# Moving the low-half split of the retention gate weights to an accumulating Pool-queue DMA, with a refit of the planner's DMA model and more keep-warm matmuls

A Trainium2 kernel in Tile, reviewed for correctness before it was run.

## The reference

~~~python
import jax, jax.numpy as jnp
from jax import lax
import numpy as np
D_MODEL = 1024
BATCH = 1
SEQ = 256
DEPTH = 2
GRID_W = 64
CTX_LEN = 256
EPS = 1e-6
ROPE_BASE = 10000.0
N_MOD = 9
D_FF = 2816
RET_HEADS = 8
RET_QK_DIM = 64
RET_V_DIM = 128
RET_CHUNK = 128
RET_QK_WIDTH = RET_HEADS * RET_QK_DIM
RET_V_WIDTH = RET_HEADS * RET_V_DIM
RET_SCALE = RET_QK_DIM ** -0.5
MLA_HEADS = 8
MLA_Q_RANK = 384
MLA_KV_RANK = 256
MLA_NOPE_DIM = 64
MLA_ROPE_DIM = 32
MLA_V_DIM = 64
MLA_QK_DIM = MLA_NOPE_DIM + MLA_ROPE_DIM
MLA_OUT_WIDTH = MLA_HEADS * MLA_V_DIM
MLA_SCALE = MLA_QK_DIM ** -0.5
Q_BLOCK = 128
IN_PARTS = (
    ("ret_q", RET_QK_WIDTH),
    ("ret_k", RET_QK_WIDTH),
    ("ret_v", RET_V_WIDTH),
    ("ret_g", RET_V_WIDTH),
    ("mla_dq", MLA_Q_RANK),
    ("mla_dkv", MLA_KV_RANK),
    ("mla_kr", MLA_ROPE_DIM),
    ("gate_ret", D_MODEL),
    ("gate_mla", D_MODEL),
)
IN_WIDTH = 2 * RET_QK_WIDTH + 2 * RET_V_WIDTH + MLA_Q_RANK + MLA_KV_RANK + MLA_ROPE_DIM + 2 * D_MODEL
ALL_PARTS = ("ret_q", "ret_k", "ret_v", "ret_g", "mla_dq", "mla_dkv", "mla_kr", "gate_ret", "gate_mla")
CTX_KV_PARTS = ("ret_k", "ret_v", "mla_dkv", "mla_kr")
kernel_name = "hybrid_retention_mla_macaron_dit"
def rmsnorm(x, gain=None):
    xf = x.astype(jnp.float32)
    y = xf * lax.rsqrt(jnp.mean(xf * xf, axis=-1, keepdims=True) + EPS)
    if gain is not None:
        y = y * gain.astype(jnp.float32)
    return y.astype(x.dtype)
def modulate(h, shift, scale):
    return h * (1.0 + scale) + shift
def swiglu(h, w1, w3, w2):
    return (jax.nn.silu(h @ w1) * (h @ w3)) @ w2
def heads(t, dim):
    return t.reshape(t.shape[0], t.shape[1], -1, dim)
def flip(t):
    return jnp.flip(t, axis=1)
def axial_rope_tables(length, n_freq):
    rows = length // GRID_W
    row = jnp.repeat(jnp.arange(rows, dtype=jnp.float32), GRID_W)
    col = jnp.tile(jnp.arange(GRID_W, dtype=jnp.float32), rows)
    inv_freq = jnp.power(ROPE_BASE, -jnp.arange(n_freq, dtype=jnp.float32) / n_freq)
    ang_r = row[:, None] * inv_freq[None, :]
    ang_c = col[:, None] * inv_freq[None, :]
    return (jnp.cos(ang_r), jnp.sin(ang_r), jnp.cos(ang_c), jnp.sin(ang_c))
def _rotate(x, cos, sin):
    n = cos.shape[-1]
    x1, x2 = x[..., :n], x[..., n:]
    cos = cos[:, None, :]
    sin = sin[:, None, :]
    return jnp.concatenate([x1 * cos - x2 * sin, x2 * cos + x1 * sin], axis=-1)
def axial_rope(x, tables):
    cos_r, sin_r, cos_c, sin_c = tables
    half = x.shape[-1] // 2
    xf = x.astype(jnp.float32)
    out = jnp.concatenate([_rotate(xf[..., :half], cos_r, sin_r),
                           _rotate(xf[..., half:], cos_c, sin_c)], axis=-1)
    return out.astype(x.dtype)
def in_projection(h, w_in, names):
    offsets = {}
    start = 0
    for name, width in IN_PARTS:
        offsets[name] = (start, width)
        start += width
    w = jnp.concatenate([w_in[:, offsets[n][0]:offsets[n][0] + offsets[n][1]] for n in names], axis=1)
    y = h @ w
    out = {}
    pos = 0
    for n in names:
        width = offsets[n][1]
        out[n] = y[..., pos:pos + width]
        pos += width
    return out
def retention_chunkwise(q, k, v, log_g, state0):
    B, L, H, dk = q.shape
    dv = v.shape[-1]
    C = RET_CHUNK
    N = L // C
    q = q.astype(jnp.float32).reshape(B, N, C, H, dk)
    k = k.astype(jnp.float32).reshape(B, N, C, H, dk)
    v = v.astype(jnp.float32).reshape(B, N, C, H, dv)
    idx = jnp.arange(C, dtype=jnp.float32)
    diff = idx[:, None] - idx[None, :]
    decay_intra = jnp.where(diff >= 0, jnp.exp(log_g[:, None, None] * jnp.maximum(diff, 0.0)), 0.0)
    scores = jnp.einsum('bnihd,bnjhd->bnhij', q, k) * decay_intra
    o_intra = jnp.einsum('bnhij,bnjhe->bnihe', scores, v)
    k_dec = k * jnp.exp(log_g[None, :] * (C - 1.0 - idx)[:, None])[:, :, None]
    kv_chunk = jnp.einsum('bnjhd,bnjhe->nbhde', k_dec, v)
    chunk_decay = jnp.exp(log_g * C)[None, :, None, None]
    def step(state, kv_n):
        return chunk_decay * state + kv_n, state
    final_state, state_prev = lax.scan(step, state0, kv_chunk)
    q_dec = q * jnp.exp(log_g[None, :] * (idx + 1.0)[:, None])[:, :, None]
    o_cross = jnp.einsum('bnihd,nbhde->bnihe', q_dec, state_prev)
    return (o_intra + o_cross).reshape(B, L, H, dv), final_state
def decayed_state(k, v, log_g):
    L = k.shape[1]
    pos = jnp.arange(L, dtype=jnp.float32)
    w = jnp.exp(log_g[None, :] * (L - 1.0 - pos)[:, None])
    return jnp.einsum('blhd,lh,blhe->bhde', k.astype(jnp.float32), w, v.astype(jnp.float32))
def retention_output(o, g_raw, ret_gn, w_ret_out):
    B, L = o.shape[0], o.shape[1]
    mu = jnp.mean(o, axis=-1, keepdims=True)
    var = jnp.mean(jnp.square(o - mu), axis=-1, keepdims=True)
    n = ((o - mu) * lax.rsqrt(var + EPS)).reshape(B, L, RET_V_WIDTH) * ret_gn.astype(jnp.float32)
    return (jax.nn.silu(g_raw) * n.astype(g_raw.dtype)) @ w_ret_out
def ret_qk(t, rope):
    t = heads(t, RET_QK_DIM)
    return t if rope is None else axial_rope(t, rope)
def mla_queries(dq, q_norm, w_uq, rope):
    q = heads(rmsnorm(dq, q_norm) @ w_uq, MLA_QK_DIM)
    if rope is None:
        return q
    return jnp.concatenate([q[..., :MLA_NOPE_DIM], axial_rope(q[..., MLA_NOPE_DIM:], rope)], axis=-1)
def mla_keys_values(dkv, kr, kv_norm, w_ukv, rope):
    kv = heads(rmsnorm(dkv, kv_norm) @ w_ukv, MLA_NOPE_DIM + MLA_V_DIM)
    k_nope, v = kv[..., :MLA_NOPE_DIM], kv[..., MLA_NOPE_DIM:]
    k_rope = kr[:, :, None, :]
    if rope is not None:
        k_rope = axial_rope(k_rope, rope)
    k_rope = jnp.broadcast_to(k_rope, k_nope.shape[:-1] + (MLA_ROPE_DIM,))
    return jnp.concatenate([k_nope, k_rope], axis=-1), v
def softmax_attend(q, k, v):
    s = jnp.einsum('bqhd,bkhd->bhqk', q, k).astype(jnp.float32) * MLA_SCALE
    p = jax.nn.softmax(s, axis=-1).astype(v.dtype)
    return jnp.einsum('bhqk,bkhe->bqhe', p, v)
def blocked_attend(q, k, v):
    B, L, H, d = q.shape
    qb = q.reshape(B, L // Q_BLOCK, Q_BLOCK, H, d).transpose(1, 0, 2, 3, 4)
    o = lax.map(lambda blk: softmax_attend(blk, k, v), qb)
    return o.transpose(1, 0, 2, 3, 4).reshape(B, L, H, v.shape[-1])
def merge(ret_b, mla_b, gate_ret, gate_mla, w_o):
    return (jax.nn.sigmoid(gate_ret) * ret_b + jax.nn.sigmoid(gate_mla) * mla_b) @ w_o
def token_mixer(h_lat, h_ctx, w_in, ret_decay_fwd, ret_decay_bwd, ret_gn,
                mla_q_norm, mla_kv_norm, w_uq, w_ukv, w_ret_out, w_mla_out, w_o,
                ret_rope, mla_rope, need_ctx_out):
    B, L = h_lat.shape[0], h_lat.shape[1]
    log_g_f = -jnp.exp(ret_decay_fwd.astype(jnp.float32))
    log_g_b = -jnp.exp(ret_decay_bwd.astype(jnp.float32))
    pl = in_projection(h_lat, w_in, ALL_PARTS)
    pc = in_projection(h_ctx, w_in, ALL_PARTS if need_ctx_out else CTX_KV_PARTS)
    kc = ret_qk(pc["ret_k"], None) * RET_SCALE
    vc = heads(pc["ret_v"], RET_V_DIM)
    if need_ctx_out:
        zero_state = jnp.zeros((B, RET_HEADS, RET_QK_DIM, RET_V_DIM), jnp.float32)
        qc = ret_qk(pc["ret_q"], None)
        oc_f, sc_f = retention_chunkwise(qc, kc, vc, log_g_f, zero_state)
        oc_b, sc_b = retention_chunkwise(flip(qc), flip(kc), flip(vc), log_g_b, zero_state)
        ret_c = retention_output(oc_f + flip(oc_b), pc["ret_g"], ret_gn, w_ret_out)
    else:
        sc_f = decayed_state(kc, vc, log_g_f)
        sc_b = decayed_state(flip(kc), flip(vc), log_g_b)
    ql = ret_qk(pl["ret_q"], ret_rope)
    kl = ret_qk(pl["ret_k"], ret_rope) * RET_SCALE
    vl = heads(pl["ret_v"], RET_V_DIM)
    ol_f, _ = retention_chunkwise(ql, kl, vl, log_g_f, sc_f)
    ol_b, _ = retention_chunkwise(flip(ql), flip(kl), flip(vl), log_g_b, sc_b)
    ret_l = retention_output(ol_f + flip(ol_b), pl["ret_g"], ret_gn, w_ret_out)
    kc_m, vc_m = mla_keys_values(pc["mla_dkv"], pc["mla_kr"], mla_kv_norm, w_ukv, None)
    ql_m = mla_queries(pl["mla_dq"], mla_q_norm, w_uq, mla_rope)
    kl_m, vl_m = mla_keys_values(pl["mla_dkv"], pl["mla_kr"], mla_kv_norm, w_ukv, mla_rope)
    k_all = jnp.concatenate([kl_m, kc_m], axis=1)
    v_all = jnp.concatenate([vl_m, vc_m], axis=1)
    mla_l = blocked_attend(ql_m, k_all, v_all).reshape(B, L, MLA_OUT_WIDTH) @ w_mla_out
    out_lat = merge(ret_l, mla_l, pl["gate_ret"], pl["gate_mla"], w_o)
    if not need_ctx_out:
        return out_lat, None
    qc_m = mla_queries(pc["mla_dq"], mla_q_norm, w_uq, None)
    mla_c = softmax_attend(qc_m, kc_m, vc_m).reshape(B, h_ctx.shape[1], MLA_OUT_WIDTH) @ w_mla_out
    out_ctx = merge(ret_c, mla_c, pc["gate_ret"], pc["gate_mla"], w_o)
    return out_lat, out_ctx
def setup_inputs(seed: int = 0) -> dict:
    key = jax.random.key(seed)
    ks = jax.random.split(key, 32)
    f32 = jnp.float32
    def nrm(k, shape, scale):
        return jax.random.normal(k, shape, f32) * scale
    base_decay = jnp.log(-jnp.log1p(-jnp.power(2.0, -5.0 - jnp.arange(RET_HEADS, dtype=f32))))
    return {
        "x": nrm(ks[0], (BATCH, SEQ, D_MODEL), 1.0),
        "c": nrm(ks[1], (BATCH, D_MODEL), 1.0),
        "ctx": nrm(ks[2], (BATCH, CTX_LEN, D_MODEL), 1.0),
        "c_ctx": nrm(ks[3], (D_MODEL,), 1.0),
        "w_ada": nrm(ks[4], (DEPTH, D_MODEL, N_MOD * D_MODEL), 0.5 * D_MODEL ** -0.5),
        "b_ada": nrm(ks[5], (DEPTH, N_MOD * D_MODEL), 0.02),
        "ffn1_w1": nrm(ks[6], (DEPTH, D_MODEL, D_FF), D_MODEL ** -0.5),
        "ffn1_w3": nrm(ks[7], (DEPTH, D_MODEL, D_FF), D_MODEL ** -0.5),
        "ffn1_w2": nrm(ks[8], (DEPTH, D_FF, D_MODEL), D_FF ** -0.5),
        "ffn2_w1": nrm(ks[9], (DEPTH, D_MODEL, D_FF), D_MODEL ** -0.5),
        "ffn2_w3": nrm(ks[10], (DEPTH, D_MODEL, D_FF), D_MODEL ** -0.5),
        "ffn2_w2": nrm(ks[11], (DEPTH, D_FF, D_MODEL), D_FF ** -0.5),
        "w_in": nrm(ks[12], (DEPTH, D_MODEL, IN_WIDTH), D_MODEL ** -0.5),
        "ret_decay_fwd": base_decay[None, :] + nrm(ks[13], (DEPTH, RET_HEADS), 0.05),
        "ret_decay_bwd": base_decay[None, :] + nrm(ks[14], (DEPTH, RET_HEADS), 0.05),
        "ret_gn": 1.0 + nrm(ks[15], (DEPTH, RET_V_WIDTH), 0.05),
        "mla_q_norm": 1.0 + nrm(ks[16], (DEPTH, MLA_Q_RANK), 0.05),
        "mla_kv_norm": 1.0 + nrm(ks[17], (DEPTH, MLA_KV_RANK), 0.05),
        "w_uq": nrm(ks[18], (DEPTH, MLA_Q_RANK, MLA_HEADS * MLA_QK_DIM), MLA_Q_RANK ** -0.5),
        "w_ukv": nrm(ks[19], (DEPTH, MLA_KV_RANK, MLA_HEADS * (MLA_NOPE_DIM + MLA_V_DIM)), MLA_KV_RANK ** -0.5),
        "w_ret_out": nrm(ks[20], (DEPTH, RET_V_WIDTH, D_MODEL), RET_V_WIDTH ** -0.5),
        "w_mla_out": nrm(ks[21], (DEPTH, MLA_OUT_WIDTH, D_MODEL), MLA_OUT_WIDTH ** -0.5),
        "w_o": nrm(ks[22], (DEPTH, D_MODEL, D_MODEL), D_MODEL ** -0.5),
        "final_norm": 1.0 + nrm(ks[23], (D_MODEL,), 0.05),
    }
def reference(x, c, ctx, c_ctx, w_ada, b_ada, ffn1_w1, ffn1_w3, ffn1_w2,
              ffn2_w1, ffn2_w3, ffn2_w2, w_in, ret_decay_fwd, ret_decay_bwd, ret_gn,
              mla_q_norm, mla_kv_norm, w_uq, w_ukv, w_ret_out, w_mla_out, w_o, final_norm):
    seq_len = x.shape[1]
    ret_rope = axial_rope_tables(seq_len, RET_QK_DIM // 4)
    mla_rope = axial_rope_tables(seq_len, MLA_ROPE_DIM // 4)
    silu_c = jax.nn.silu(c)
    silu_cc = jax.nn.silu(c_ctx)
    xc = ctx
    for l in range(DEPTH):
        last = l == DEPTH - 1
        mod = (silu_c @ w_ada[l] + b_ada[l])[:, None, :]
        mod_c = (silu_cc @ w_ada[l] + b_ada[l])[None, None, :]
        sh1, sc1, g1, sh2, sc2, g2, sh3, sc3, g3 = jnp.split(mod, N_MOD, axis=-1)
        csh1, csc1, cg1, csh2, csc2, cg2, csh3, csc3, cg3 = jnp.split(mod_c, N_MOD, axis=-1)
        x = x + 0.5 * g1 * swiglu(modulate(rmsnorm(x), sh1, sc1), ffn1_w1[l], ffn1_w3[l], ffn1_w2[l])
        xc = xc + 0.5 * cg1 * swiglu(modulate(rmsnorm(xc), csh1, csc1), ffn1_w1[l], ffn1_w3[l], ffn1_w2[l])
        o_lat, o_ctx = token_mixer(
            modulate(rmsnorm(x), sh2, sc2), modulate(rmsnorm(xc), csh2, csc2),
            w_in[l], ret_decay_fwd[l], ret_decay_bwd[l], ret_gn[l],
            mla_q_norm[l], mla_kv_norm[l], w_uq[l], w_ukv[l],
            w_ret_out[l], w_mla_out[l], w_o[l], ret_rope, mla_rope, not last)
        x = x + g2 * o_lat
        x = x + 0.5 * g3 * swiglu(modulate(rmsnorm(x), sh3, sc3), ffn2_w1[l], ffn2_w3[l], ffn2_w2[l])
        if not last:
            xc = xc + cg2 * o_ctx
            xc = xc + 0.5 * cg3 * swiglu(modulate(rmsnorm(xc), csh3, csc3), ffn2_w1[l], ffn2_w3[l], ffn2_w2[l])
    return rmsnorm(x, final_norm)
_drawn_inputs = setup_inputs
def setup_inputs(seed=0):
    import zlib
    import numpy as np
    out = dict(_drawn_inputs(seed))
    spreads = {}
    factors = {'ret_gn': 7.01, 'mla_q_norm': 8.0, 'mla_kv_norm': 8.0}
    for name, (base, spread) in spreads.items():
        noise = np.random.default_rng([zlib.crc32(name.encode()), seed]).standard_normal(out[name].shape)
        drawn = base * np.exp(spread * noise) if base else spread * noise
        out[name] = __import__('jax').numpy.asarray(drawn.astype(out[name].dtype))
    for name, factor in factors.items():
        out[name] = (out[name] * factor).astype(out[name].dtype)
    return out
~~~

## The kernel before

This version passed the check below.

Parts that the change does not touch are left out, as marked.

~~~python
import bisect
import heapq
import math
from collections import deque
from contextlib import ExitStack, contextmanager
import concourse.bass as bass
import concourse.tile as tile
from concourse import mybir
from concourse.masks import make_identity
from concourse._compat import with_exitstack
F32 = mybir.dt.float32
F32R = mybir.dt.float32r
AF = mybir.ActivationFunctionType
ALU = mybir.AluOpType
AX = mybir.AxisListType
P = 128
KD = 8
LAT = 256
TOK = 512
NL = 2
NM = 22
EPS = 1e-6
PARTS = ((0,6),(6,14),(14,22))
RET_SCALE = 0.125
MLA_SCALE = 96.0 ** -0.5
ROPE_Q = (2, 1, 3, 0)
ZERO_Q = (3, 0, 2, 1)
SH1, SC1, G1, SH2, SC2, G2, SH3, SC3, G3 = range(9)
LOOK_DMA = 4
LOOK_SPLIT = 4
N_RAW = 4
N_HL = 4
N_T = 51
N_U = 14
N_MM = 4
N_TAIL = 3
N_WARM = 20
N_PE_ADA = 5
N_KEEP = 5
URGENT = 1000
N_FIRST = 2
N_RQ = (1,3)
N_EARLY = 2
EARLY_FILL = .8
FILL = (2,0,0,.5)
LATE = 200
HOLD = .1
POOL_K = (1,4,6)
class Pair:
    def __init__(self, hi, lo):
        self.hi, self.lo = hi, lo
class Halves:
    def __init__(self, *parts):
        self.parts = parts
    def __getitem__(self, key):
        rows, cols = key
        i, c = divmod(cols.start, TOK)
        return self.parts[i][rows, c:c + cols.stop - cols.start]
class Buffer:
    def __init__(self, kind, width, dt, tile=None):
# ... lines 61 to 70 left out
class View:
    def __init__(self, buf, path, shape, strides, p0, p1, c0):
        self.buf, self.path, self.shape, self.strides = buf, path, shape, strides
        self.p0, self.p1, self.c0 = p0, p1, c0
        self.c1 = c0 + 1 + sum((n - 1) * s for n, s in zip(shape[1:], strides))
    def __getitem__(self, key):
        key = key if isinstance(key, tuple) else (key,)
        p0, p1, c0 = self.p0, self.p1, self.c0
        shape, strides = [], []
        for d, n in enumerate(self.shape):
            k = key[d] if d < len(key) else slice(None)
            a, b = (k, k + 1) if isinstance(k, int) else k.indices(n)[:2]
            if d == 0:
                p0, p1 = p0 + a, p0 + b
                shape.append(b - a)
                continue
            c0 += a * self.strides[d - 1]
            if not isinstance(k, int):
                shape.append(b - a)
                strides.append(self.strides[d - 1])
        return View(self.buf, self.path + [lambda t: t[key]], shape, strides, p0, p1, c0)
    def rearrange(self, pattern, **sizes):
        left, right = (s.strip() for s in pattern.split("->"))
        dims, at, group = {}, 0, None
        for word in left.replace("(", " ( ").replace(")", " ) ").split():
            if word == "(":
                group = []
            elif word == ")":
                n, stride = self.shape[at], self.strides[at - 1]
                known = math.prod(sizes.get(g, 1) for g in group)
                for g in reversed(group):
                    size = sizes.get(g, n // known)
                    dims[g] = (size, stride)
                    stride *= size
                group, at = None, at + 1
            elif group is not None:
                group.append(word)
            else:
                dims[word] = (self.shape[at], self.strides[at - 1] if at else None)
                at += 1
        order = [dims[w] for w in right.split()]
        return View(self.buf, self.path + [lambda t: t.rearrange(pattern, **sizes)], [n for n, _ in order],
                    [s for _, s in order[1:]], self.p0, self.p1, self.c0)
    def unsqueeze(self, d):
        return View(self.buf, self.path + [lambda t: t.unsqueeze(d)], self.shape[:d] + [1] + self.shape[d:],
                    self.strides[:d - 1] + [0] + self.strides[d - 1:], self.p0, self.p1, self.c0)
    def to_broadcast(self, shape):
        strides = [s if n == m else 0 for n, m, s in zip(self.shape[1:], shape[1:], self.strides)]
        return View(self.buf, self.path + [lambda t: t.to_broadcast(shape)], list(shape), strides, self.p0, self.p1, self.c0)
    def overlaps(self, o):
        return self.p0 < o.p1 and o.p0 < self.p1 and self.c0 < o.c1 and o.c0 < self.c1
    def covers(self, o):
        return self.p0 <= o.p0 and o.p1 <= self.p1 and self.c0 <= o.c0 and o.c1 <= self.c1
    def get(self):
        t = self.buf.tile
        for f in self.path:
            t = f(t)
        return t
class Node:
    __slots__ = ("calls", "engine", "cost", "table", "port", "prio", "index", "waits", "after", "bufs", "new", "ready", "start", "end")
    def __init__(self, engine, prio, index):
        self.engine, self.prio, self.index = engine, prio, index
        self.calls, self.cost, self.table, self.port = [], 0.0, None, False
        self.waits, self.after, self.bufs, self.new = set(), [], {}, []
        self.ready, self.start, self.end = 0.0, None, None
class Plan:
    LAG = {"SP": 910.0, "PE": 197.0, "ACT": 131.0, "DVE": 131.0, "POOL": 75.0}
    LAG_TO = {"PE": 275.0, "POOL": 158.0}
    TABLE = 1283.0
    LONG, FAR, HOLD = 500.0, 1000, HOLD
    COLD = 7000.0
    def __init__(self, tc):
        self.tc = tc
        self.nodes, self.kinds = [], {}
        self.block, self.shift, self.held = None, 0, []
    def slots(self, kind, pool, count, width):
        self.kinds[kind] = (pool, count, width)
    def new(self, kind, n, dt=F32, **dims):
        return Buffer(kind, self.kinds[kind][2], dt).view(n, **dims)
    @contextmanager
    def together(self):
        self.block = False
        yield
        self.block = None
    @contextmanager
    def ahead(self, n):
        self.shift += n
        yield
        self.shift -= n
    @contextmanager
    def behind(self, node):
        self.held.append(node)
        yield
        self.held.pop()
    def add(self, engine, call, args, kwargs, writes, reads, cost, table, port):
        if self.block:
            node = self.block
        else:
            node = Node(engine, len(self.nodes) - self.shift, len(self.nodes))
            self.nodes.append(node)
            node.waits.update(self.held)
            if self.block is False:
                self.block = node
        node.calls.append((call, args, kwargs))
        node.cost += cost
        node.table = table
        node.port = node.port or port
        for v in reads + writes:
            b = v.buf
            node.waits.update(n for w, n in b.wrote if w.overlaps(v))
            if b.kind in ("m", "a") and b.wrote:
                node.waits.add(b.wrote[-1][1])
            if b.kind is not None:
                node.bufs[b] = None
                if b.first is None:
                    b.first = node.index
        for v in writes:
            b = v.buf
            node.waits.update(n for r, n in b.read if r.overlaps(v))
            b.wrote = [(w, n) for w, n in b.wrote if not v.covers(w)] + [(v, node)]
            b.read = [(r, n) for r, n in b.read if not v.covers(r)]
        for v in reads:
            v.buf.read.append((v, node))
        node.waits.discard(node)
        return node
    def order(self):
        nodes, engines = self.nodes, sorted({n.engine for n in self.nodes})
        left = {}
        for n in nodes:
            left[n] = len(n.waits)
            for w in n.waits:
                w.after.append(n)
            for b in n.bufs:
                b.left += 1
        free = {k: [(0.0, i) for i in range(c)] for k, (_, c, _) in self.kinds.items()}
        due = {k: [] for k in self.kinds}
        for b in {b: None for n in nodes for b in n.bufs}:
            bisect.insort(due[b.kind], b.first)
        clock = dict.fromkeys(engines, 0.0)
        later = {e: [] for e in engines}
        avail = {e: [] for e in engines}
        stuck = {k: [] for k in self.kinds}
        dma, table, port = 0.0, None, 0.0
        for n in nodes:
            if not left[n]:
                heapq.heappush(later[n.engine], (0.0, n.index, n))
        done = []
        def room(n, now):
            need = {}
            for b in n.new:
                need.setdefault(b.kind, []).append(b.first)
            for k, firsts in need.items():
                c = len(firsts)
                before = bisect.bisect_left(due[k], n.index) - sum(i < n.index for i in firsts)
                f = free[k]
                if len(f) - before < c:
                    return k, None
                if f[c - 1][0] > now:
                    return k, f[c - 1][0]
            return None
        while len(done) < len(nodes):
            best = None
            for e in engines:
                if avail[e]:
                    t = clock[e]
                elif later[e]:
                    t = max(clock[e], later[e][0][0])
                else:
                    continue
                if best is None or t < best[0]:
                    best = (t, e)
            assert best, "the slots do not suffice"
            now, e = best
            while later[e] and later[e][0][0] <= now:
                n = heapq.heappop(later[e])[2]
                heapq.heappush(avail[e], (n.prio, n.index, n))
            n = heapq.heappop(avail[e])[2]
            if e != "PE" and n.cost > self.LONG:
                soon = [t for t, _, m in later[e] if m.prio < n.prio - self.FAR and t - now < self.HOLD * n.cost]
                if soon:
                    heapq.heappush(avail[e], (n.prio, n.index, n))
                    clock[e] = min(soon)
                    continue
            n.new = [b for b in n.bufs if b.slot is None]
            if n.new:
                r = room(n, now)
                if r:
                    if r[1] is None:
                        stuck[r[0]].append(n)
                    else:
                        heapq.heappush(later[e], (r[1], n.index, n))
                    continue
            for b in n.new:
                b.slot = free[b.kind].pop(0)[1]
                due[b.kind].remove(b.first)
            n.start = now
            if e == "SP":
                clock[e] = now + 475.0
                n.end = dma = max(now + 1100.0, dma) + n.cost
            else:
                if n.table not in (None, table):
                    now, table = now + self.TABLE, n.table
                if n.port:
                    now = max(now, port)
                    port = now + n.cost
                slow = 2.0 if e == "PE" and now < self.COLD else 1.0
                n.end = clock[e] = now + slow * n.cost
            done.append(n)
            changed = {b.kind for b in n.new}
            for b in n.bufs:
                b.left -= 1
                if not b.left:
                    bisect.insort(free[b.kind], (n.end + self.LAG[e], b.slot))
                    changed.add(b.kind)
            for k in changed:
                for s in stuck[k]:
                    heapq.heappush(later[s.engine], (max(now, s.ready), s.index, s))
                stuck[k] = []
            for a in n.after:
                t = n.end
                if a.engine != e or e != "PE":
                    t += max(self.LAG[e], self.LAG_TO.get(a.engine, 0.0))
                a.ready = max(a.ready, t)
                left[a] -= 1
                if not left[a]:
                    heapq.heappush(later[a.engine], (a.ready, a.index, a))
        return done
    def emit(self):
        resolve = lambda v: v.get() if isinstance(v, View) else v
        done = self.order()
        with self.tc.manual_schedule():
            for n in done:
                for b in n.new:
                    pool, _, width = self.kinds[b.kind]
                    tag = f"{b.kind}{b.slot}"
                    b.tile = pool.tile([P, width], b.dt, tag=tag, name=tag)
                for call, args, kwargs in n.calls:
                    call(*[resolve(v) for v in args], **{k: resolve(v) for k, v in kwargs.items()})
                n.calls = None
class Engine:
    def __init__(self, plan, name, real):
        self.plan, self.name, self.real = plan, name, real
    def __getattr__(self, method):
        call = getattr(self.real, method)
        def record(*args, **kwargs):
            views = [v for v in list(args) + list(kwargs.values()) if isinstance(v, View)]
            out = [v for k in ("out", "accum_out") if isinstance(v := kwargs.get(k), View)]
            if "out" not in kwargs and args and isinstance(args[0], View):
                out.append(args[0])
            reads = [v for v in views if not any(v is o for o in out)]
            table = {AF.Silu: 0, AF.Exp: 1, AF.Tanh: 1}.get(args[2]) if method == "activation" else None
            return self.plan.add(self.name, call, args, kwargs, out, reads, self.cost(method, out, reads, kwargs), table,
                                 self.port(method, out, reads, kwargs))
        return record
    def port(self, method, out, reads, kwargs):
        if self.name == "POOL":
            return method != "memset"
        if self.name != "DVE" or any(v.buf.kind in ("m", "a") for v in out + reads):
            return False
        big = [v for v in reads if math.prod(v.shape[1:]) > 1]
        return len(big) > 1 or (method in ("tensor_copy", "tensor_scalar") and math.prod(out[0].shape[1:]) > 8)
    def cost(self, method, out, reads, kwargs):
        big = max(out + reads, key=lambda v: math.prod(v.shape[1:]))
        n = math.prod(big.shape[1:])
        psum = any(v.buf.kind in ("m", "a") for v in out + reads)
        pointers = sum(isinstance(kwargs.get(k), View) for k in ("bias", "scale", "scalar", "scalar1", "scalar2"))
        if self.name == "SP":
            return big.shape[0] * n * 4 / 400.0
        if self.name == "PE":
            rows, cols = out[0].shape[0], math.prod(out[0].shape[1:])
            if method == "transpose":
                return 110.0
            single = reads[0].buf.dt == F32R
            passes = 1 if single else 4
            if single and rows == P:
                return cols / 2.25 + 4.3
            if rows < P:
                return passes * cols / 2.4 * rows / P + (0.28 * cols - 5.0 if rows == 32 else 50.0)
            return max(passes * cols / 2.4 + 2.7, 215.0 if passes == 4 else 107.0)
        if self.name == "ACT":
            return 0.834 * n + (50.0 if psum else 93.0) + 91.0 * pointers + (96.0 if "accum_out" in kwargs else 0.0)
        if self.name == "POOL":
            if kwargs.get("op") == ALU.pow:
                return 300.0 + 165.0 * n
            if method == "memset":
                return 60.0 + 0.78 * n
            return (300.0 + 0.93 * n if method == "tensor_scalar" else 130.0 + 2.13 * n)
        if method == "reciprocal":
            return 65.0 + 6.25 * n
        double = method in ("tensor_copy", "tensor_scalar") and not psum
        return 64.0 + (0.53 if double else 1.052) * n + 63.0 * pointers
@with_exitstack
def kernel_body(
    ctx: ExitStack,
    tc: tile.TileContext,
    xT: bass.AP,
    small: bass.AP,
    consts: bass.AP,
    w_ada0: bass.AP,
    w_ada: bass.AP,
    w_ada1: bass.AP,
    c_row: bass.AP,
    w13: bass.AP,
    w1a: bass.AP,
# ... lines 375 to 388 left out
):
    nc = tc.nc
    plan = Plan(tc)
    sp, act, dve, pool, pe = (Engine(plan, n, e) for n, e in (
        ("SP", nc.sync), ("ACT", nc.scalar), ("DVE", nc.vector), ("POOL", nc.gpsimd), ("PE", nc.tensor)))
    cp = ctx.enter_context(tc.tile_pool(name="cp", bufs=1))
    tp = ctx.enter_context(tc.tile_pool(name="tp", bufs=1))
    pp = ctx.enter_context(tc.tile_pool(name="pp", bufs=1, space=bass.MemoryType.PSUM))
    for kind, p, count, width in (
        ("raw", tp, N_RAW, 1024), ("wh", tp, N_HL, 1024), ("wl", tp, N_HL, 1024), ("t", tp, N_T, TOK), ("u", tp, N_U, LAT),
        ("s", tp, 48, 8), ("m", pp, N_MM, TOK), ("a", pp, 8 - N_MM, TOK),
    ):
        plan.slots(kind, p, count, width)
    def C(shape, name, dt=F32, init=None):
        t = cp.tile(list(shape), dt, tag=name, name=name)
        if init is not None:
            init(t)
        strides = [math.prod(shape[d + 1:]) for d in range(1, len(shape))]
        return View(Buffer(None, 0, dt, t), [], list(shape), strides, 0, P, 0)
    def T(n=TOK, dt=F32, **dims):
        return plan.new("t", n, dt, **dims)
    def U(n=LAT, **dims):
        return plan.new("u", n, **dims)
    def SM(n, **dims):
        return plan.new("s", n, **dims)
    def PM(n=TOK, **dims):
        return plan.new("m", n, **dims)
    def PA(n=TOK, **dims):
        return plan.new("a", n, **dims)
    sm = C([P, 226], "sm")
    sp.dma_start(out=sm, in_=small)
# ... lines 420 to 444 left out
    DIFF = cst[:, 1024:1408]
    QPOS = cst[:, 1408:1920].rearrange("p (f t) -> p f t", f=2)
    KPOS = cst[:, 1920:1924].rearrange("p (t f) -> p t f", t=2)
# ... lines 448 to 458 left out
            for f in range(2):
                dve.tensor_scalar(out=kdec[:, :, t, :, f], in0=v[:, :, f, :], scalar1=KPOS[:, t, f:f + 1], scalar2=None,
                                  op0=ALU.mult)
        act.activation(kdec, kdec, AF.Exp)
        dve.tensor_scalar(out=gnh, in0=gnT, scalar1=0.5, scalar2=None, op0=ALU.mult)
    mods = {(l, m): C([P, KD, 2], f"mod{l}_{m}") for l in range(NL) for m in range(9)}
    steps = []
    def step(fn, *chunks):
        steps.append((chunks, fn))
    def split_w(raw, n, kind):
        if kind == "raw":
            return raw
        if kind == "t":
            hi, lo = Halves(T(dt=F32R), T(dt=F32R)), Halves(T(dt=F32R), T(dt=F32R))
            for i in range(2):
                r = raw[:, i * TOK:(i + 1) * TOK]
                act.copy(out=hi.parts[i], in_=r)
                dve.tensor_tensor(out=lo.parts[i], in0=r, in1=hi.parts[i], op=ALU.subtract)
        else:
            hi, lo = plan.new("wh", n, F32R), plan.new("wl", n, F32R)
            act.copy(out=hi, in_=raw)
            dve.tensor_tensor(out=lo, in0=raw, in1=hi, op=ALU.subtract)
        return Pair(hi, lo)
    def run_steps():
        flat = [c for ch, _ in steps for c in ch]
        raws, ready = [], []
        def dma_to(n):
            for ap, size, _ in flat[len(raws):n]:
                raws.append(plan.new("raw", size))
                sp.dma_start(out=raws[-1], in_=ap)
        def split_to(n):
            dma_to(n)
            for i in range(len(ready), min(n, len(flat))):
                ready.append(split_w(raws[i], flat[i][1], flat[i][2]))
        at = 0
        for i, (ch, fn) in enumerate(steps):
            if i:
                dma_to(at + len(ch) + LOOK_DMA)
                split_to(at + len(ch) + LOOK_SPLIT)
            at += len(ch)
            fn(*ready[at - len(ch):at])
    def mm3(ps, W, X, ks, t0, t1, first=True, last=True):
        n = len(ks)
        for i, (wi, xi) in enumerate(ks):
            wh, wl = W.hi[:, wi * P:(wi + 1) * P], W.lo[:, wi * P:(wi + 1) * P]
            xh, xl = X[xi].hi[:, t0:t1], X[xi].lo[:, t0:t1]
            with plan.together():
                pe.matmul(ps, lhsT=wh, rhs=xh, start=(first and i == 0), stop=False)
                pe.matmul(ps, lhsT=wl, rhs=xh, start=False, stop=False)
                pe.matmul(ps, lhsT=wh, rhs=xl, start=False, stop=(last and i == n - 1))
    def kk(n, off=0, xoff=0):
        return [(off + i, xoff + i) for i in range(n)]
    def new_pair():
        return Pair(T(dt=F32R), T(dt=F32R))
    def split_x(src, n, hi_copy=None):
        p = new_pair()
        (hi_copy or act.copy)(out=p.hi[:, :n], in_=src)
        dve.tensor_tensor(out=p.lo[:, :n], in0=src, in1=p.hi[:, :n], op=ALU.subtract)
        return p
    class Norm:
        def __init__(self, n_tiles, apart=False):
            self.n, self.left, self.apart = n_tiles, n_tiles, apart
            self.acc, self.ms, self.bc, self.last = {}, {}, {}, {}
        def add(self, src, a, b):
            self.left -= 1
            for t in range(a, b, LAT):
                o = t % LAT
                n = min(LAT, b - t)
                sq = U(n)
                node = act.activation(sq, src[:, t:t + n], AF.Square)
                if self.apart and not self.left:
                    self.last[t - o] = sq
                elif o == 0 and t - o not in self.acc:
                    assert n == LAT
                    self.acc[t - o] = sq
                else:
                    acc = self.acc[t - o][:, o:o + n]
                    dve.tensor_tensor(out=acc, in0=acc, in1=sq, op=ALU.add)
            return node
        def stats(self, a, n):
            c, o = n // P, a % LAT
# ... lines 540 to 547 left out
            dve.tensor_scalar(out=ms, in0=st, scalar1=1.0 / (P * self.n), scalar2=EPS, op0=ALU.mult, op1=ALU.add)
            pool.tensor_tensor(out=rstd, in0=ms, in1=mhalf[:, 0:c], op=ALU.pow)
            self.ms[a] = rstd
        def spread(self, a, n):
# ... lines 552 to 557 left out
        def finish(self, a, n=LAT):
            if a not in self.bc:
                if a not in self.ms:
                    self.stats(a, n)
                self.spread(a, n)
            return self.bc.pop(a)
    def make_h(y, pair, l, m_sh, k, a):
        j = a // LAT
        sh, sc = mods[l, m_sh], mods[l, m_sh + 1]
        h = U()
        act.activation(pair.hi[:, a:a + LAT], y, AF.Identity, bias=sh[:, k, j:j + 1], scale=sc[:, k, j:j + 1])
        e, f = (dve, pool) if k % 2 else (pool, dve)
        e.tensor_scalar(out=h[:, :], in0=y, scalar1=sc[:, k, j:j + 1], scalar2=sh[:, k, j:j + 1], op0=ALU.mult, op1=ALU.add)
        f.tensor_tensor(out=pair.lo[:, a:a + LAT], in0=h[:, :], in1=pair.hi[:, a:a + LAT], op=ALU.subtract)
    def modulated(nrm, H, l, m_sh, a, n):
        bc = nrm.finish(a, n)
# ... lines 574 to 576 left out
        for k in range(KD):
# ... lines 578 to 581 left out
            if k in POOL_K:
                act.activation(u, u, AF.Identity, bias=shift)
                pool.tensor_tensor(out=p.lo[:, t], in0=u, in1=p.hi[:, t], op=ALU.subtract)
            else:
                dve.scalar_tensor_tensor(out=p.lo[:, t], in0=u, scalar=shift, in1=p.hi[:, t], op0=ALU.add, op1=ALU.subtract)
    def finish_mod(t, m):
        if m in (SC1, SC2, SC3):
# ... lines 589 to 591 left out
    def ada_steps(l, m):
# ... lines 593 to 595 left out
        def add(b):
            def f(raw):
                if b == 0:
                    sums.append(SM(8))
                    if both:
                        sums.append(SM(8))
                with plan.ahead(-LATE):
                    dve.scalar_tensor_tensor(out=junk, in0=raw, scalar=1.0, in1=crow[:, 0:1024], op0=ALU.mult, op1=ALU.mult,
                                             accum_out=sums[0][:, b:b + 1])
                    if both:
                        dve.scalar_tensor_tensor(out=junk, in0=raw, scalar=1.0, in1=crow[:, 1024:2048], op0=ALU.mult,
                                                 op1=ALU.mult, accum_out=sums[1][:, b:b + 1])
            return f
        def fin():
# ... lines 610 to 612 left out
            sums.clear()
        return [([(w_ada[l, m, b], 1024, "raw")], add(b)) for b in range(KD)] + [((), fin)]
    def last_gate():
        l, m = NL - 1, G3
        raw = {}
        def load():
            for k in range(KD):
                for i in range(2):
                    raw[k, i] = T()
                    sp.dma_start(out=raw[k, i], in_=w_ada1[k, :, i * TOK:(i + 1) * TOK])
        def f():
            ps = PA(LAT)
            for k in range(KD):
                with plan.together():
                    for g in range(4):
                        r = raw[k, g // 2]
                        pe.matmul(ps[32 * g:32 * g + 32, :], lhsT=cs[:, k, :], rhs=r[:, LAT * (g % 2):LAT * (g % 2 + 1)],
                                  start=(k == 0), stop=(k == KD - 1), tile_position=(0, 32 * g))
# ... lines 631 to 718 left out
    def ffn(l, w1, w3, w2, m_sh, m_g, nrm_in, nrm_out, n_tok, n_next, fill, pre=None):
        box = {}
        G = {}
# ... lines 722 to 783 left out
    RMASK = [(i + 16) % 32 for i in range(32)]
    MMASK = [(i // 16) * 16 + (i % 16 + 8) % 16 for i in range(32)]
# ... lines 786 to 792 left out
    def mixer(l, nrm_in, nrm_out, full):
        NQ = TOK if full else LAT
# ... lines 795 to 827 left out
        KT, QT = {}, {}
# ... lines 829 to 870 left out
        VM = {}
# ... lines 872 to 904 left out
        RQ, RK, RV, SG = {}, {}, {}, {}
        def rqk(D, i, n, scale):
            def f(w):
                ps = PM()
# ... lines 909 to 914 left out
        def rv(n, c):
            def f(w):
                if c == 0:
                    box["rv"] = [PM() for _ in range(4)]
                H = box["h"]
# ... lines 920 to 932 left out
            return f
        def g_step(m):
            def f(w):
                ps = PM()
# ... lines 937 to 942 left out
        SS, PT, MO = {}, {}, {}
        NTQ = NQ // P
        QK = {}
# ... lines 946 to 949 left out
        def mla_scores(h):
            def f():
                Q, K = QK.pop(h)
# ... lines 953 to 1006 left out
        DL, QD, S, O, R = {}, {}, {}, {}, {}
# ... lines 1008 to 1025 left out
        KS, QS = {}, {}
# ... lines 1027 to 1089 left out
        def ret_av(j):
            def f():
                for half in range(NQ // LAT):
                    ps = PA(t=2, e=2, d=P)
                    for t in range(2):
                        ts = slice(t * P, (t + 1) * P)
                        for e in range(2):
                            h = 2 * j + e
                            n, co = divmod(h * P, 512)
                            for s in range(2):
                                pe.matmul(ps[:, t, e, :], lhsT=S[h, half, s][:, ts], rhs=RV[n, 2 * half + s][:, co:co + P],
                                          start=(s == 0), stop=(s == 1 and half == 1))
                            if half == 0:
                                pe.matmul(ps[:, t, e, :], lhsT=Q2[j][:, e, ts], rhs=S2[j][:, e, :], start=False, stop=True)
                    mv = SM(8, c=4, i=2)
                    for t in range(2):
# ... lines 1106 to 1110 left out
                    dve.tensor_scalar(out=ve[:, :], in0=mv[:, :, 1], scalar1=EPS, scalar2=None, op0=ALU.add)
                    pool.tensor_tensor(out=rstd[:, :], in0=ve[:, :], in1=mhalf[:, 0:4], op=ALU.pow)
                    o = T(t=2, e=2, d=P)
                    for t in range(2):
                        for e in range(2):
                            c = 2 * t + e
                            dve.tensor_scalar(out=o[:, t, e, :], in0=ps[:, t, e, :], scalar1=mv[:, c, 0:1],
                                              scalar2=rstd[:, c:c + 1], op0=ALU.subtract, op1=ALU.mult)
                    O[j, half] = o
                    del ps
# ... lines 1121 to 1146 left out
        MG = {}
        def gate(nm, m, done=False):
            def f(w):
                ps = PM()
# ... lines 1151 to 1153 left out
                t = T()
                act.activation(t[:, :NQ], ps[:, :NQ], AF.Tanh, scale=0.5)
                box[nm, m] = t
            return f
# ... lines 1158 to 1206 left out
        for h in range(8):
            a = [mla_split(h)] if h == 0 else []
            if h < 7:
                a.append(mla_split(h + 1))
            a.append(mla_scores(h))
            if h >= 1:
                a.append(mla_tr(h - 1))
            if h >= 2 and h % 2 == 0:
                a.append(mla_pv(h // 2 - 1))
            att.append(a)
        att.append([mla_tr(7)])
        att.append([mla_pv(3), masks(0), ret_split(0)])
        for i, (f, w) in enumerate(proj):
            if i < len(att):
                for a in att[i]:
                    step(a)
            step(f, w)
            ada_fill(FILL[1])
        for i in range(8):
            if i % 2 == 0:
                step(ret_state(i // 2))
                step(ret_scores(i // 2))
                if i >= 2:
                    step(ret_out(i // 2 - 1))
            step(g_step(i), W("g", i))
            if i % 2 == 0:
                step(ret_av(i // 2))
                if i < 6:
                    step(masks(i // 2 + 1))
                    step(ret_split(i // 2 + 1))
            ada_fill(FILL[2])
        for i in range(4):
            for m in (2 * i, 2 * i + 1):
                step(gate("gm", m), W("gm", m))
            if i == 0:
                step(ret_out(3))
            step(mo_step(i), chunk(w_mo[l, i]))
            ada_fill(FILL[3])
        for m in range(8):
            step(gate("gr", m, m == 7), W("gr", m))
            if m % 2:
                ada_fill(FILL[3])
        for m in range(8):
            step(ro_step(m), chunk(w_ro[l, m]))
            if m % 2:
                ada_fill(FILL[3])
        ada_flush(l, SC3)
        if not full:
            step(load_last_gate)
        n_tail = N_TAIL if full else 0
# ... lines 1257 to 1262 left out
    NS = 3
    pre = {"h": None, "G": {}}
    def start():
# ... lines 1266 to 1273 left out
        def load(k):
# ... lines 1275 to 1278 left out
            else:
                for i, m in enumerate((SH1, SC1)):
                    ada[k, i] = t = plan.new("wh" if k >= KD - 2 else "raw", 1024)
                    sp.dma_start(out=t, in_=w_ada[0, m, k])
            for i in range(2):
# ... lines 1284 to 1302 left out
        with plan.ahead(-LATE):
            fill = PA(P)
            for _ in range(N_KEEP):
                pe.matmul(fill, lhsT=ones, rhs=ones, start=True, stop=True)
            del fill
# ... lines 1308 to 1311 left out
        H = [None] * KD
        def ada_stage(k):
            shift, scale = mods[0, SH1][:, k, :], mods[0, SC1][:, k, :]
            b0, b1 = bT[:, 0, SH1, k:k + 1], bT[:, 0, SC1, k:k + 1]
            if k < N_PE_ADA:
# ... lines 1317 to 1327 left out
            else:
                sums = SM(4)
                for i in range(2):
# ... lines 1331 to 1333 left out
                    dve.scalar_tensor_tensor(out=junk, in0=r, scalar=1.0, in1=crow[:, 1024:2048], op0=ALU.mult, op1=ALU.mult,
                                             accum_out=sums[:, 2 * i + 1:2 * i + 2])
            dve.tensor_scalar(out=scale, in0=sums[:, 2:4], scalar1=b1, scalar2=1.0, op0=ALU.add, op1=ALU.add)
            dve.tensor_scalar(out=shift, in0=sums[:, 0:2], scalar1=b0, scalar2=None, op0=ALU.add)
        banks = {}
        def hidden(k):
            H[k] = p = new_pair()
            for a in (0, LAT):
                j, t = a // LAT, slice(a, a + LAT)
                u = U()
                shift, scale = mods[0, SH1][:, k, j:j + 1], mods[0, SC1][:, k, j:j + 1]
                dve.scalar_tensor_tensor(out=u, in0=x[k][:, t], scalar=scale, in1=bcs[a], op0=ALU.mult, op1=ALU.mult)
                act.activation(p.hi[:, t], u, AF.Identity, bias=shift)
                dve.scalar_tensor_tensor(out=p.lo[:, t], in0=u, scalar=shift, in1=p.hi[:, t], op0=ALU.add, op1=ALU.subtract)
        def main(k):
            for m in range(NS):
# ... lines 1350 to 1366 left out
    for l in range(NL):
        full = l == 0
        n1, n2, n3 = Norm(KD), Norm(KD, not full), Norm(KD, not full)
        ada_flush(l, SC1)
        ffn(l, w1a, w3a, w2a, SH1, G1, nrm, n1, TOK, TOK, 1, pre if l == 0 else None)
# ... lines 1372 to 1377 left out
    def final():
        xg = [T(LAT) for _ in range(3)]
        for k in range(3):
            act.activation(xg[k], x[k][:, 0:LAT], AF.Copy, scale=fnT[:, k:k + 1])
        bc = n_last.finish(0)
        bs = U()
# ... lines 1384 to 1396 left out
def _constants(np):
    f = np.float32
    def tables(n):
        row = np.repeat(np.arange(4, dtype=f), 64)
        col = np.tile(np.arange(64, dtype=f), 4)
# ... lines 1402 to 1409 left out
        return np.tile(np.concatenate(cos), (reps, 1)), np.tile(np.concatenate(sin), (reps, 1))
# ... lines 1411 to 1416 left out
def _arrays(inp, np):
    g = {k: np.asarray(v) for k, v in inp.items()}
    def mtiles(w):
        L, K, M = w.shape
# ... lines 1421 to 1467 left out
_ORDER = ["xT", "small", "consts", "w_ada0", "w_ada", "w_ada1", "c_row", "w13", "w1a", "w3a", "w2a", "w1b", "w3b", "w2b", "w_m", "w_v",
          "w_uq", "w_uk", "w_uv", "w_ro", "w_mo", "w_o"]
def kernel(**inputs):
# ... lines 1471 to 1478 left out
    for name in _ORDER:
        a = laid[name]
        arrays[f"in_{name}_dram"] = a
        args.append(nc.dram_tensor(f"in_{name}_dram", a.shape, _mybir.dt.from_np(a.dtype), kind="ExternalInput").ap())
    args.append(nc.dram_tensor("out_0_dram", (8, 128, 256), _mybir.dt.float32, kind="ExternalOutput").ap())
# ... lines 1484 to 1489 left out
~~~

## The change

The change takes the `hi`/`lo` split of the retention gate weights off VectorE. ScalarE writes the rounded high half and its negative, and a Pool-queue DMA adds the raw weights onto the negative, which leaves the residual `raw - hi` in `lo`. The static planner learns to price such a DMA, with new issue, latency and rate constants for the SP loads too. The number of early keep-warm matmuls rises from 5 to 20 so that TensorE stays warm while the first loads arrive.

~~~diff
--- before.py
+++ after.py
@@ -35,9 +35,9 @@
 N_MM = 4
 N_TAIL = 3
 N_WARM = 20
 N_PE_ADA = 5
-N_KEEP = 5
+N_KEEP = 20
 URGENT = 1000
 N_FIRST = 2
 N_RQ = (1,3)
 N_EARLY = 2
@@ -126,20 +126,21 @@
         for f in self.path:
             t = f(t)
         return t
 class Node:
-    __slots__ = ("calls", "engine", "cost", "table", "port", "prio", "index", "waits", "after", "bufs", "new", "ready", "start", "end")
+    __slots__ = ("calls", "engine", "cost", "table", "port", "moved", "prio", "index", "waits", "after", "bufs", "new", "ready", "start", "end")
     def __init__(self, engine, prio, index):
         self.engine, self.prio, self.index = engine, prio, index
-        self.calls, self.cost, self.table, self.port = [], 0.0, None, False
+        self.calls, self.cost, self.table, self.port, self.moved = [], 0.0, None, False, 0.0
         self.waits, self.after, self.bufs, self.new = set(), [], {}, []
         self.ready, self.start, self.end = 0.0, None, None
 class Plan:
     LAG = {"SP": 910.0, "PE": 197.0, "ACT": 131.0, "DVE": 131.0, "POOL": 75.0}
     LAG_TO = {"PE": 275.0, "POOL": 158.0}
     TABLE = 1283.0
     LONG, FAR, HOLD = 500.0, 1000, HOLD
     COLD = 7000.0
+    FIRST, ISSUE, LATENCY, RATE = 2000.0, 560.0, 2000.0, 380.0
     def __init__(self, tc):
         self.tc = tc
         self.nodes, self.kinds = [], {}
         self.block, self.shift, self.held = None, 0, []
@@ -209,9 +210,9 @@
         clock = dict.fromkeys(engines, 0.0)
         later = {e: [] for e in engines}
         avail = {e: [] for e in engines}
         stuck = {k: [] for k in self.kinds}
-        dma, table, port = 0.0, None, 0.0
+        dma, table, port = self.FIRST, None, 0.0
         for n in nodes:
             if not left[n]:
                 heapq.heappush(later[n.engine], (0.0, n.index, n))
         done = []
@@ -264,10 +265,14 @@
                 b.slot = free[b.kind].pop(0)[1]
                 due[b.kind].remove(b.first)
             n.start = now
             if e == "SP":
-                clock[e] = now + 475.0
-                n.end = dma = max(now + 1100.0, dma) + n.cost
+                clock[e] = now + self.ISSUE
+                n.end = dma = max(now + self.LATENCY, dma) + n.cost
+            elif n.moved:
+                clock[e] = now + n.cost
+                dma = max(now + self.LATENCY, dma) + n.moved
+                n.end = dma + 1800.0
             else:
                 if n.table not in (None, table):
                     now, table = now + self.TABLE, n.table
                 if n.port:
@@ -318,14 +323,17 @@
             if "out" not in kwargs and args and isinstance(args[0], View):
                 out.append(args[0])
             reads = [v for v in views if not any(v is o for o in out)]
             table = {AF.Silu: 0, AF.Exp: 1, AF.Tanh: 1}.get(args[2]) if method == "activation" else None
-            return self.plan.add(self.name, call, args, kwargs, out, reads, self.cost(method, out, reads, kwargs), table,
+            node = self.plan.add(self.name, call, args, kwargs, out, reads, self.cost(method, out, reads, kwargs), table,
                                  self.port(method, out, reads, kwargs))
+            if self.name == "POOL" and method == "dma_start":
+                node.moved += 1.5 * out[0].shape[0] * math.prod(out[0].shape[1:]) * 4 / 270.0
+            return node
         return record
     def port(self, method, out, reads, kwargs):
         if self.name == "POOL":
-            return method != "memset"
+            return method not in ("memset", "dma_start")
         if self.name != "DVE" or any(v.buf.kind in ("m", "a") for v in out + reads):
             return False
         big = [v for v in reads if math.prod(v.shape[1:]) > 1]
         return len(big) > 1 or (method in ("tensor_copy", "tensor_scalar") and math.prod(out[0].shape[1:]) > 8)
@@ -334,9 +342,9 @@
         n = math.prod(big.shape[1:])
         psum = any(v.buf.kind in ("m", "a") for v in out + reads)
         pointers = sum(isinstance(kwargs.get(k), View) for k in ("bias", "scale", "scalar", "scalar1", "scalar2"))
         if self.name == "SP":
-            return big.shape[0] * n * 4 / 400.0
+            return big.shape[0] * n * 4 / Plan.RATE
         if self.name == "PE":
             rows, cols = out[0].shape[0], math.prod(out[0].shape[1:])
             if method == "transpose":
                 return 110.0
@@ -349,8 +357,10 @@
             return max(passes * cols / 2.4 + 2.7, 215.0 if passes == 4 else 107.0)
         if self.name == "ACT":
             return 0.834 * n + (50.0 if psum else 93.0) + 91.0 * pointers + (96.0 if "accum_out" in kwargs else 0.0)
         if self.name == "POOL":
+            if method == "dma_start":
+                return 870.0
             if kwargs.get("op") == ALU.pow:
                 return 300.0 + 165.0 * n
             if method == "memset":
                 return 60.0 + 0.78 * n
@@ -476,9 +486,13 @@
                 dve.tensor_tensor(out=lo.parts[i], in0=r, in1=hi.parts[i], op=ALU.subtract)
         else:
             hi, lo = plan.new("wh", n, F32R), plan.new("wl", n, F32R)
             act.copy(out=hi, in_=raw)
-            dve.tensor_tensor(out=lo, in0=raw, in1=hi, op=ALU.subtract)
+            if kind == "d":
+                act.activation(lo, raw, AF.Copy, scale=-1.0)
+                pool.dma_start(out=lo, in_=raw, accum_op=ALU.add)
+            else:
+                dve.tensor_tensor(out=lo, in0=raw, in1=hi, op=ALU.subtract)
         return Pair(hi, lo)
     def run_steps():
         flat = [c for ch, _ in steps for c in ch]
         raws, ready = [], []
@@ -1227,9 +1241,9 @@
                 step(ret_state(i // 2))
                 step(ret_scores(i // 2))
                 if i >= 2:
                     step(ret_out(i // 2 - 1))
-            step(g_step(i), W("g", i))
+            step(g_step(i), W("g", i, "d"))
             if i % 2 == 0:
                 step(ret_av(i // 2))
                 if i < 6:
                     step(masks(i // 2 + 1))
~~~

## The check

The check is the build for the chip, then a run in the instruction-level simulator with its race detector on. The run must end, and the outputs must be finite and agree with the reference within bounds. The ways it can end:

A. it passes
B. a data race: two accesses to the same memory (SBUF, PSUM or DRAM) that nothing orders, a PSUM bank conflict among them
C. a semaphore race: a wait that different increments can meet, or an increment or clear that is not ordered with a wait and can change what the wait sees
D. deadlock or hang: instructions wait on each other for ever, whether the build finds the cycle, the simulator stops, or the run times out
E. NaN or inf turns up in an output or on the way
F. wrong values: finite, but they differ from the reference by more than the check allows
G. a read of memory that was never written or still holds another tile's data, or an access out of bounds
H. the build refuses the kernel: no space, an operand or instruction that the hardware rules do not allow, or a check of the builder such as low-precision accumulation
I. the chip stops the program with an error

## The review, before the run

**The new split, `kind == "d"`.** `act.copy(out=hi, in_=raw)` gives the raw weights rounded to F32R. `act.activation(lo, raw, AF.Copy, scale=-1.0)` gives the same value with the sign flipped, because round-to-nearest is symmetric. `pool.dma_start(out=lo, in_=raw, accum_op=ALU.add)` then leaves `raw - hi`. The sign and operand order are right. The residual needs only about as many bits as the high rounding dropped, so a final rounding to F32R costs almost nothing. `Copy` with a `scale` is already used in `final()`.

**Order on `lo`.** ACT writes it, the DMA reads and writes it, and PE reads it in `mm3`. The recorder lists `lo` only as a write of the DMA. `add` still takes waits for writes as well: `for v in reads + writes: ... node.waits.update(n for w, n in b.wrote if w.overlaps(v))`. The DMA therefore follows the ACT write. As it covers the view, it becomes the sole entry in `b.wrote`, so every matmul follows it. Tile sees the same write-after-write across processors and waits for DMA completion before PE reads.

**Order on `raw`.** SP loads it, ACT reads it twice, and the DMA reads it last. `v.buf.read.append((v, node))` records the DMA, and `b.left` holds the slot until the DMA is placed in the order. The next SP load into that slot must wait for the DMA's completion. No bytes are reused in flight.

**Slots.** N_RAW and N_HL stay at 4. The DMA node directly follows the two ACT nodes in program order, so program-order liveness is unchanged. `room` grants a slot only if `len(f) - before >= c`, which keeps a slot for every earlier buffer. Longer modelled times therefore cannot starve the lowest node. `emit` follows one topological order, so instructions wait only on earlier ones.

**Planner code.**
- `moved` is in `__slots__` and initialised to 0.0.
- `plan.add` returns the node before `node.moved += ...`.
- For 128 x 1024 fp32 the increment is 1.5 * 524288 / 270, about 2913 ns.
- `cost` returns 870 for `dma_start`, and `port` returns False for it.
- `args[2]` is `AF.Copy`, so `table` is None.
- These numbers only reorder work; real waits come from Tile.

**Keep-warm.** Twenty matmuls write one `PA(P)` tile with `start=True, stop=True`, and none depends on anything but its predecessor and `ones`. They hold one of the four "a" banks a little longer, then release it. Nothing reads the result.

**DMA rules.** Accumulation and an fp32-to-F32R cast are both limited to the Pool queue, per the Trainium skill's "DMA: Bandwidth & Descriptors", and this DMA is issued there. Source and destination are both SBUF, with 4 KiB contiguous per partition on 128 partitions. The 1024 elements per row are under the 2048-element limit of the accumulate unit. Each destination element is named once. With 8 gate chunks in each of two layers there are 16 such DMAs, which is light for descriptors.

**Least trusted place.** The accumulating DMA combines accumulation with a differing dtype: `lo` is F32R and `raw` is F32. If a builder check demands equal dtypes or treats F32R as a low-precision accumulator, the build refuses it. If the source were cast to F32R before the add, `lo` would become exactly zero and the gate weights would keep only the high half. That would be finite but less accurate. The documented rule ties both the accumulation and the cast to the Pool queue, and nothing shown forbids the pair. The specific constants (870, 270, 1800) read like a fit to traces in which this DMA ran.

**Smaller doubt.** `W("g", i, "d")` needs a third parameter on `W`, whose body is not shown. Chunks already carry a kind, and `split_w` already has a "t" kind, so a default kind argument is likely.

**Unaffected.** `g_step` receives a `Pair` of the same shape and dtypes, and `mm3` slices it as before. SBUF and PSUM allocations do not grow.

Chances: A 0.72, B 0.03, C 0.01, D 0.03, E 0.01, F 0.08, G 0.01, H 0.10, I 0.01.

Forecast: A.

## The result

The version passed the check. It also gave the right result on a Trainium2 chip.

## Which parts matter

Each of these was run through the same check:

- the change without its part at lines 322 to 327 (from `return self.plan.add(self.name, call, args, kwargs, out, reads, self.c`) of the kernel before: passed the check
- the change without its part at lines 480 to 1231 (from `dve.tensor_tensor(out=lo, in0=raw, in1=hi, op=ALU.subtract)`) of the kernel before: passed the check

## Why

The change puts one new hardware operation into the `hi`/`lo` split and refits a planner that chooses the order and the slots. The full version passed the check and gave the right result on a Trainium2 chip. Two runs with a part left out also passed.

**Order on `lo`.** ScalarE writes `lo`, the Pool DMA reads and rewrites it, and TensorE reads it in `mm3`. The recorder lists `lo` only as an output of the DMA, so the true read is not named. The order holds because `add` also takes waits for outputs: `for v in reads + writes:` followed by `node.waits.update(n for w, n in b.wrote if w.overlaps(v))`. The DMA therefore comes after `act.activation(lo, raw, AF.Copy, scale=-1.0)`. It covers the view, so it replaces that write in `b.wrote`, and every later matmul that reads `lo` waits on the DMA. Had that wait update covered reads only, the planner could have emitted the DMA first. It would then have added onto bytes that were not yet written (not run).

**Reuse of `raw`.** `node.bufs[b] = None` in `add` counts the DMA as a user of `raw`. The slot returns to `free` only when `b.left` reaches zero, which is after the DMA has its place in `done`. Tile derives the real wait from the emitted order, so the next SP load into that slot follows the DMA. If the DMA had not been listed in `node.bufs`, the planner could have handed the slot on before placing the DMA (not run).

**The numbers.** `hi` is the rounded weight and `lo` starts as its negative, so `accum_op=ALU.add` of `raw` leaves `raw - hi`. Without `scale=-1.0`, `lo` would become roughly twice the weight and the gate products would be far off (not run).

**The queue.** The Trainium skill's "DMA: Bandwidth & Descriptors" ties both accumulation and a cast to the GpSimd queue, and counts a float32r destination of a float32 source as a cast. The code uses `pool.dma_start`. By that page's table the same call on `sp` would be refused at build (not run).

**The planner.** Without the part at lines 322 to 327, `moved` stays 0.0 and `port` returns True for the DMA. The planner then prices it as an ordinary 870 ns Pool operation that holds the shared port. That version passed, so this pricing is not what makes the DMA safe. It shifts order, slot choice and estimated time; the waits come from Tile.

**The rest of the change.** Without the part at lines 480 to 1231, the old VectorE subtract is back while `N_KEEP = 20`, `FIRST`, `ISSUE`, `LATENCY` and `RATE` remain. That version passed too, so the order planned from those constants and the 20 keep-warm matmuls pass the check without the DMA. Those matmuls write one `PA(P)` tile, each with `start=True, stop=True`, and the next line shown is `del fill`.

**What is not settled.** Passing does not show that `lo` holds the exact residual. Had the source been rounded to F32R before the add, `lo` would be zero and the gate weights would keep only their high half. Whether the check's bounds would reject that is not shown. No run reports speed, so the value of the move is open as well.

## On a chip

A simulator pass alone leaves open how the chip rounds when an accumulating DMA writes an F32R destination, and whether the order holds under real DMA timing. The Trainium skill's "DMA: Bandwidth & Descriptors" says the accumulate reads its destination and writes it later with nothing holding the bytes in between, so only the semaphore waits protect `lo`. This version did give the right result on a Trainium2 chip, which is good evidence but does not show the exact bits of `lo`.

## The review in hindsight

The forecast of A was right. The step that decided it was reading `for v in reads + writes` and seeing that the DMA waits for the ScalarE write although `lo` is recorded only as an output. The second was the claim "These numbers only reorder work; real waits come from Tile." The run without the part at lines 322 to 327 is consistent with this for the DMA's pricing, though the numbers also steer which slot a buffer gets.

It placed its least trust in accumulation combined with a differing dtype, gave refusal by the build 0.10, and closed the point with the rule on the Pool queue. The build accepted the pair. The doubt about a third parameter of `W` is also answered by the build.

One statement goes further than its support: "because round-to-nearest is symmetric" takes the rounding mode of an F32R write as given, and nothing shown states it. The argument needs that both ScalarE writes round in the same way and that rounding treats both signs alike. The review also noted that a zero `lo` would be "finite but less accurate" without asking whether the check could see that, and the passing runs leave this open.

## What to carry to other kernels

When a compute instruction is replaced by an accumulating DMA, check that the dependency tracker orders the DMA after earlier writes of its destination, even where it records the destination as written only, that the earlier writer has completed before the DMA is issued, and that the later reader waits for the DMA's completion. Check that the issuing queue permits accumulation and any cast between the two dtypes. Where a static planner emits a dependency-respecting order and the framework derives the waits, ask of each changed cost number whether it can affect anything but order; here such numbers also steer slot choice, and the check also passed with the DMA's special pricing removed.
